# A change to a kernel

A Trainium2 kernel in raw Bass. Each change is traced through the code before it is run; then its result is given, and at the end why.

## The inputs

From the reference program:

~~~python
D_MODEL = 1024
BATCH = 1
SEQ = 512
DEPTH = 2
DEC_BATCH = 8
DEC_SEQ = 1
PAST_LEN = 1024
PAGE_SIZE = 128
N_MIXERS = 2
N_NSA_LAYERS = (DEPTH + 1) // 2
N_SSM_LAYERS = DEPTH // 2
N_HEADS = 16
HEAD_DIM = 64
N_KV_HEADS = 4
GROUP = N_HEADS // N_KV_HEADS
CMP_BLOCK = 32
CMP_STRIDE = 16
CMP_RATIO = CMP_BLOCK // CMP_STRIDE
SEL_BLOCK = 64
TOP_N = 16
WINDOW = 512
Q_CHUNK = 64
ROPE_THETA = 10000.0
Q_W = N_HEADS * HEAD_DIM
KV_W = N_KV_HEADS * HEAD_DIM
IN_W = Q_W + 6 * KV_W + 3 * N_HEADS
SSM_GROUP = 16
SSM_GROUPS = D_MODEL // SSM_GROUP
SSM_STATE = 64
D_FF = 4 * D_MODEL
EPS = 1e-6
NEG = -1e30
FORCE = 1e9
kernel_name = 'nsa_s5_hybrid_decoder_step'
~~~

The reference program's inputs, by name, type and shape:

~~~text
x_prompt: float32 [1, 512, 1024]
x_sample: float32 [8, 1, 1024]
cache_kv_cmp: float32 [1, 80, 128, 2, 4, 64]
cache_kv_sel: float32 [1, 80, 128, 2, 4, 64]
cache_kv_win: float32 [1, 8, 512, 2, 4, 64]
state_ssm: float32 [1, 8, 2, 64, 64]
page_table: int32 [8, 8]
norm_g: float32 [2, 4, 1024]
mlp_w1: float32 [2, 1024, 4096]
mlp_w2: float32 [2, 4096, 1024]
nsa_w_in: float32 [1, 1024, 2608]
nsa_w_o: float32 [1, 1024, 1024]
nsa_cmp_w1: float32 [1, 2, 2048, 64]
nsa_cmp_w2: float32 [1, 2, 64, 64]
nsa_cmp_pe: float32 [1, 2, 32, 64]
s5_a_re: float32 [1, 64, 64]
s5_a_im: float32 [1, 64, 64]
s5_log_dt: float32 [1, 64]
s5_b_re: float32 [1, 64, 64, 16]
s5_b_im: float32 [1, 64, 64, 16]
s5_c_re: float32 [1, 64, 16, 64]
s5_c_im: float32 [1, 64, 16, 64]
s5_d: float32 [1, 1024]
s5_w_glu: float32 [1, 1024, 1024]
s5_b_glu: float32 [1, 1024]
~~~

## The kernel

This version passes the check below. Parts that the changes do not touch are left out, as marked.

~~~python
from contextlib import ExitStack, contextmanager
import numpy as np
import concourse.bass as bass
from concourse import mybir
F32 = mybir.dt.float32
I32 = mybir.dt.int32
ACT = mybir.ActivationFunctionType
ALU = mybir.AluOpType
AX = mybir.AxisListType
P = 128
D = 1024
SEQ = 512
NB = 8
T = SEQ + NB
HALF = T // 2
KD = D // P
QT = SEQ // P
DFF = 4 * D
KF = DFF // P
NH, HD, NKV, GRP = 16, 64, 4, 4
KVW = NKV * HD
ROW = 2 * KVW
PAST, PAGE = 1024, 128
# ... lines 24 to 26 left out
STRIDE = 16
# ... lines 28 to 36 left out
G, CH, NS = 64, 16, 64
GP = G // 2
L = 8
NCH = SEQ // L
# ... lines 41 to 71 left out
class Core:
# ... lines 73 to 77 left out
    def place(self, name, shape, offset, dt=F32):
        return self.nc.alloc_sbuf_tensor_at(name, shape, dt, offset=self.base + offset)
    def sem(self, name):
        self.sems.append(self.nc.alloc_semaphore(name=name))
        return self.sems[-1]
# ... lines 83 to 91 left out
def rows_of(t):
    return P if t < QT else NB
CK = 8
NG = 512
# ... lines 96 to 101 left out
def stage_out_mlp(c, layer, w_mix, x, y, places, first, tables):
    nc, ps = c.nc, c.psum
# ... lines 104 to 119 left out
    filled, up_done, step_done, last_filled = (c.sem(f"{name}_{s}") for s in ("bank_filled", "up_product_done", "down_product_done", "last_bank_filled"))
# ... lines 121 to 134 left out
        at = (layer * 4 + which) * KD + k
# ... lines 136 to 159 left out
        at = q % 2 * P
        return w[(3 + q // 2) % 2], at, NG // 2 + at
    def down_slot(d):
        at = d % 2 * (NG // 2)
# ... lines 164 to 177 left out
    with nc.Block() as block:
# ... lines 179 to 221 left out
        def _(pe):
            def start_bank(n):
                if 8 <= n < A_FILLS + 8:
                    pe.wait_ge(mix_kept, n - 7)
                if 12 <= n < A_FILLS:
                    pe.wait_ge(tables.c_kept, n - 11)
                if n == A_FILLS + 5:
                    pe.wait_ge(h_read, 1)
            def product(n, s, k, src, kk, last):
# ... lines 231 to 406 left out
        def _(act):
# ... lines 408 to 453 left out
            for h in range(2):
                for i in range(4 * h, 4 * h + 4):
                    act.wait_ge(filled, A_FILLS + i + 1)
# ... lines 457 to 459 left out
            for q in range(PAIRS):
# ... lines 461 to 464 left out
                nc.scalar.copy(p1_up, ps[:, U1, 0:HALF]).then_inc(up_kept, 1)
                for e in range(4):
# ... lines 467 to 471 left out
                    elif e == 3:
                        tables.all_stored(act)
                        nc.scalar.copy(late_t[1][:], up_t[:, 2]).then_inc(t_moved, 1)
                        nc.scalar.copy(late_t[0][:, KC:2 * KC], up_t[:, 1]).then_inc(t_moved, 1)
                        nc.scalar.copy(late_t[2][:], up_t[:, 3, 0:KC - 1]).then_inc(t_moved, 1)
                        nc.scalar.copy(late_t[3][:], up_t[:, 3, KC - 1:]).then_inc(t_moved, 1)
                        nc.scalar.copy(late_t[0][:, 0:KC], up_t[:, 0]).then_inc(t_moved, 1)
# ... lines 479 to 484 left out
            for r in range(PASSES):
# ... lines 486 to 488 left out
                nc.scalar.copy(p1_down, ps[:, B1, 0:HALF]).then_inc(p1_kept, 1)
# ... lines 490 to 500 left out
        def _(dve):
            ve = nc.vector
            def add(r, n, h):
# ... lines 504 to 517 left out
            def h_square_read(h):
                dve.wait_ge(h_summed, h + 1)
                ve.tensor_scalar(hrs[:, h], ps[:, H_BANKS[h], 0:HALF], EPS, None, ALU.add).then_inc(h_read, 1)
# ... lines 521 to 523 left out
            def join(r, h, s0, s1):
                for s in range(s0, s1):
# ... lines 526 to 528 left out
                    if 1 <= s <= KD:
                        k = s - 1
                        dve.wait_ge(scaled[r], h * KD + k + 1)
                        ve.tensor_add(c.hT[:, k, cols(h)], c.hT[:, k, cols(h)], y[:, k, cols(h)]).then_inc(joined[r], 1)
# ... lines 533 to 703 left out
def stage_glu_mlp(c, layer, w_mix, x, y, places, first, bias):
    nc, ps = c.nc, c.psum
# ... lines 706 to 717 left out
    filled, up_done, step_done, last_filled = (c.sem(f"{name}_{s}") for s in ("bank_filled", "up_product_done", "down_product_done", "last_bank_filled"))
# ... lines 719 to 733 left out
        at = (layer * 4 + which) * KD + k
# ... lines 735 to 753 left out
        at = q % 2 * P
        return w[(3 + q // 2) % 2], at, NG // 2 + at
    def down_slot(d):
        at = d % 2 * (NG // 2)
# ... lines 758 to 761 left out
    with nc.Block() as block:
        @block.sync
        def _(sp):
            for j in range(1, 2 + GROUPS_U):
                if 2 <= j < 5:
                    sp.wait_ge(filled, 8 * (j - 1))
# ... lines 768 to 786 left out
            for kk in range(2):
                half = slice(kk * NG, (kk + 1) * NG)
                for t in (2, 3, 4):
# ... lines 790 to 796 left out
                    sp.dma_start(dst, yr[0:rows_of(t), t, half]).then_inc(y_written, 16)
            sp.wait_ge(y_written, 16 * 8)
        @block.tensor
        def _(pe):
            def start_bank(n):
                if 8 <= n < A_FILLS + 8:
                    pe.wait_ge(mix_kept, n - 7)
                if n == A_FILLS + 5:
                    pe.wait_ge(h_rooted, 1)
            def product(n, s, k, src, kk, last):
# ... lines 807 to 811 left out
                if kk == last:
                    mm.then_inc(filled, 1)
# ... lines 814 to 819 left out
            def part(bank, left, right, fresh, ends, sem):
# ... lines 821 to 978 left out
        def _(act):
# ... lines 980 to 983 left out
            def keep_mix(n):
                act.wait_ge(filled, n + 1)
# ... lines 986 to 991 left out
            def keep_last(h, m):
# ... lines 993 to 995 left out
                nc.scalar.copy(y[:, LAST + m, cols(h)], bank).then_inc(last_kept, 1)
# ... lines 997 to 1005 left out
            def feed(h, k0, k1):
                for k in range(k0, k1):
                    act.wait_ge(joined["mix"], h * KD + k + 1)
                    nc.scalar.mul(x[:, k, cols(h)], c.hT[:, k, cols(h)], gain(2, k)).then_inc(x_ready, 1)
                    if h * KD + k >= 2:
                        act.wait_ge(h_added, h * KD + k - 1)
                    nc.scalar.activation(hsq[:, k % 2], c.hT[:, k, cols(h)], ACT.Square).then_inc(h_squared, 1)
# ... lines 1013 to 1033 left out
            for q in range(PAIRS):
# ... lines 1035 to 1039 left out
                nc.scalar.copy(p1_up, ps[:, B1, 0:HALF]).then_inc(up_kept, 1)
# ... lines 1041 to 1044 left out
            for r in range(PASSES):
# ... lines 1046 to 1048 left out
                nc.scalar.copy(p1_down, ps[:, B1, 0:HALF]).then_inc(p1_kept, 1)
# ... lines 1050 to 1055 left out
            for n in range(4):
                t, kk = n // 2, n % 2
                act.wait_ge(y_turned, n + 1)
                nc.scalar.copy(yr[:, t, kk * NG:(kk + 1) * NG], ps[:, Y_BANKS[t][kk], :]).then_inc(act_kept, 1)
            keep_last(1, 1)
            root("down", 1)
            for n in (0, 1, 2, 3, 5):
                t, kk = n % 3 + 2, n // 3
                act.wait_ge(y_turned, n + 5)
                nc.scalar.copy(yr[0:rows_of(t), t, kk * NG:(kk + 1) * NG], ps[0:rows_of(t), Y_BANKS[t][kk], :]).then_inc(act_kept, 1)
        @block.vector
        def _(dve):
            ve = nc.vector
            def add(r, n, h):
# ... lines 1070 to 1075 left out
            def add_mix(n):
# ... lines 1077 to 1079 left out
                add("mix", n, h)
            def add_down(n):
                add("down", n, n % 4 // 2)
# ... lines 1083 to 1090 left out
            def join(r, h, s0, s1):
                for s in range(s0, s1):
# ... lines 1093 to 1097 left out
                    if 1 <= s <= KD:
                        k = s - 1
                        dve.wait_ge(scaled[r], h * KD + k + 1)
                        ve.tensor_add(c.hT[:, k, cols(h)], c.hT[:, k, cols(h)], y[:, k, cols(h)]).then_inc(joined[r], 1)
# ... lines 1102 to 1126 left out
            def weight_sums(i, half):
# ... lines 1128 to 1131 left out
                if half == 0:
# ... lines 1133 to 1139 left out
                    elif i >= PAIRS + 2:
# ... lines 1141 to 1156 left out
            def hidden_sums(s, half):
                t, k0 = down_t[s % 2], s % NCHUNK * CK
                if half == 0:
                    if s == 1:
                        dve.wait_ge(up_done, 7 * PAIRS)
                    elif s >= 2:
# ... lines 1163 to 1169 left out
            for n in range(4):
                dve.wait_ge(filled, A_FILLS + n + 1)
# ... lines 1172 to 1179 left out
            for n in range(4, 8):
                dve.wait_ge(filled, A_FILLS + n + 1)
# ... lines 1182 to 1208 left out
            for s in range(STEPS):
                r, chunk = divmod(s, NCHUNK)
# ... lines 1211 to 1250 left out
def stage_project(c):
    nc, ps = c.nc, c.psum
    w_in = c.dram["nsa_w_in"][0].rearrange("(k p) n -> p k n", p=P)
    nblk = 5
    HN = NG // 2
    loaded, x_in, g_in = c.sem("const_loaded"), [c.sem(f"x_in{t}") for t in range(QT + 1)], c.sem("g_rows_in")
    turned, h_kept, x_kept, preset = c.sem("x_turned"), c.sem("h_kept"), c.sem("x_kept"), c.sem("x_preset")
    g_turned, g_kept, sel_made = c.sem("g_turned"), c.sem("g_kept"), c.sem("x_sel_made")
    squared, rooted, inverse, diag_made, spread, rs_kept = (c.sem(f"x_{n}") for n in ("squared", "rooted", "inverse", "diag_made", "spread", "rs_kept"))
    tables, s5_in, s5_turned, s5_kept = c.sem("tables_loaded"), c.sem("s5_rows_in"), c.sem("s5_turned"), c.sem("s5_kept")
# ... lines 1261 to 1267 stand in the diff
    def lay(name, shape, offset):
        return nc.alloc_sbuf_tensor_at(name, shape, F32, offset=c.kv_offset + offset)
    xr = lay("x_rows", [P, QT + 1, D], 0)
# ... lines 1271 to 1276 left out
    with ExitStack() as mine:
        w = c.buf("proj_w", [P, 2, KD, NG], ctx=mine)
        wg = c.buf("proj_gate_w", [P, KD, 3 * NH], ctx=mine)
        tmp = c.buf("proj_tmp", [P, T], ctx=mine)
        swapped = [tmp, c.buf("q_swapped", [P, T], ctx=mine)]
        rope_t = c.buf("rope_t", [P, 2, T], ctx=mine)
        rs_tok = c.buf("rs_tok", [P, 2, QT + 1], ctx=mine)
        sel = c.buf("x_sel", [P, NB], ctx=mine)
        old = c.qz[:, 0].rearrange("p a b x -> p (a b x)")
        rs = old[:, 0:T]
        parts = old[:, 2 * P * 4:2 * P * 4 + NG]
        rope = c.qz[:, 1, 1].rearrange("p b x -> p (b x)")[:, 0:(QT + 1) * HD].rearrange("p (t i d) -> p t i d", i=2, d=HD // 2)
        nq, nrow = 2 * KD, 3 * (QT + 1)
# ... lines 1290 to 1299 stand in the diff
                sp.dma_start(c.ident[:], c.dram["c_ident"]).then_inc(loaded, 16)
                sp.dma_start(g_rows[:], c.dram["norm_g"].rearrange("l w (k p) -> (l w k) p", p=P)).then_inc(g_in, 16)
                for t in range(QT):
                    sp.dma_start(xr[:, t, :], c.dram["x_prompt"][0, t * P:(t + 1) * P, :]).then_inc(x_in[t], 16)
                sp.dma_start(xr[0:NB, QT, :], c.dram["x_sample"][:, 0, :]).then_inc(x_in[QT], 16)
                for h in range(2):
                    sp.dma_start(w[:, 0, :, h * HN:(h + 1) * HN], w_in[:, :, h * HN:(h + 1) * HN]).then_inc((half_landed, landed[0])[h], 16)
                sp.dma_start(rope_t[:], c.dram["c_ropeT"]).then_inc(table_landed, 16)
                sp.dma_start(w[:, 1], w_in[:, :, bass.ts(1, NG)]).then_inc(landed[1], 16)
                sp.dma_start(rope[:], c.dram["c_rope"]).then_inc(table_landed, 16)
                for i, name in enumerate(("s5_a_re", "s5_a_im")):
# ... lines 1311 to 1315 left out
                for b, name in ((c.causal[:], "c_causal"), (c.cmask[:], "c_cmask"), (c.own[:], "c_own"),
                                (c.group[:], "c_group"), (c.over[:], "c_over"), (c.blk[:], "c_blk"),
                                (c.sign[:], "c_sign")):
# ... lines 1319 to 1324 stand in the diff
                        sp.wait_ge(roped, m - 1)
                    for to in range(4):
                        src = to ^ 1
                        sp.dma_start(swapped[m % 2][32 * to:32 * to + 32, :], c.qT[32 * src:32 * src + 32, m, :]).then_inc(swap_landed[m % 2], 16)
                for j in range(2, nblk):
                    for m in ((0, 1, 2), (3, 4, 5, 6), (7,))[j - 2]:
# ... lines 1331 to 1344 stand in the diff
                            dst = c.dram[f"{names[b]}_sample"][0, :, 0].rearrange("t s h d -> t (s h d)")
                        else:
                            dst = c.dram["kv_win_sample"][0, :, WIN - 1].rearrange("t s h d -> t (s h d)")
                        sp.dma_start(dst, c.kv[0:rows_of(t), t, b, :]).then_inc(written, 16)
                c.kv_written = (written, 16 * nrow)
# ... lines 1350 to 1362 stand in the diff
                        nc.tensor.matmul(ps[:, 7, t * P:(t + 1) * P], c.ones[:], diag[:, t, :], start=True, stop=True)
                    nc.tensor.matmul(ps[:, 6, 0:NB], c.ones[0:NB, :], diag[0:NB, QT, 0:NB], start=True, stop=True).then_inc(spread, 1)
                pe.wait_ge(loaded, 16)
                pe.wait_ge(g_in, 16)
                nc.tensor.transpose(ps[:, 4, 0:8 * KD], g_rows[:], c.ident[0:8 * KD, 0:8 * KD]).then_inc(g_turned, 1)
                for i in range(2 * (QT + 1)):
                    t, kk = i // 2, i % 2
                    n = rows_of(t)
                    if kk == 0:
                        pe.wait_ge(x_in[t], 16)
                    if i >= 4:
                        pe.wait_ge(h_kept, i - 3)
# ... lines 1375 to 1382 left out
                for j in range(2):
                    if j == 1:
                        pe.wait_ge(landed[1], 16)
                    for m in range(4):
                        if j == 0 and m % 2 == 0:
                            pe.wait_ge((half_landed, landed[0])[m // 2], 16)
                        for h in range(2):
                            if step == 1:
                                pe.wait_ge(x_kept, 2 * (QT + 1))
                            if step == 2:
                                pe.wait_ge(h_kept, 2 * (QT + 1))
                            for k in range(KD):
                                start_bank(k)
                                mm = nc.tensor.matmul(ps[:, bank_of(step), 0:HALF], w[:, j, k, m * P:(m + 1) * P],
                                                      c.xT[:, k, h * HALF:(h + 1) * HALF],
                                                      start=(k == 0), stop=(k == KD - 1))
                            mm.then_inc(filled, 1)
                            step += 1
                        if j * 4 + m == 1:
                            spread_rs()
                    pe.drain().then_inc(block_read, 1)
                pe.wait_ge(s5_in, 16 * 7)
                pe.wait_ge(rs_kept, 1)
                for i in range(2):
                    nc.tensor.transpose(ps[:, 6, i * P:i * P + G], a_g[:, i].rearrange("g d n -> g (d n)"), c.ident[0:G, 0:G])
# ... lines 1408 to 1448 stand in the diff
                for i in range(2 * (QT + 1)):
                    t, kk = i // 2, i % 2
                    n = rows_of(t)
                    act.wait_ge(x_kept, i + 1)
                    nc.scalar.copy(c.hT[:, kk * 4:kk * 4 + 4, t * P:t * P + n],
                                   ps[:, i % 4, :].rearrange("p (k t) -> p k t", k=4)[:, :, 0:n]).then_inc(h_kept, 1)
                for t in range(QT + 1):
                    n = rows_of(t)
# ... lines 1457 to 1459 left out
                act.wait_ge(squared, QT + 1)
                nc.scalar.activation(stat[:, 1, 0:QT], stat[:, 0, 0:QT], ACT.Sqrt, scale=1.0 / D, bias=c.eps[:]).then_inc(rooted, 1)
                nc.scalar.activation(stat[0:NB, 1, QT:], stat[0:NB, 0, QT:], ACT.Sqrt, scale=1.0 / D, bias=c.eps[0:NB]).then_inc(rooted, 1)
# ... lines 1463 to 1486 stand in the diff
                def linked(ins):
                    nonlocal links
# ... lines 1489 to 1495 left out
                nc.vector.tensor_reduce(sel[:], c.ident[:].rearrange("p (q b) -> p b q", q=4)[:, 32 - NB:], AX.X, ALU.add).then_inc(sel_made, 1)
                dve.wait_ge(g_kept, 1)
                for i in range(2 * (QT + 1)):
                    t, kk = i // 2, i % 2
                    n = rows_of(t)
                    dve.wait_ge(turned, i + 1)
                    nc.vector.tensor_mul(c.xT[:, kk * 4:kk * 4 + 4, t * P:t * P + n],
# ... lines 1503 to 1505 left out
                for rows, ts in ((slice(0, P), slice(0, QT)), (slice(0, NB), slice(QT, QT + 1))):
                    nc.vector.reciprocal(rs_tok[rows, 0, ts], stat[rows, 1, ts]).then_inc(inverse, 1)
                dve.wait_ge(inverse, 2)
                for rows, ts in ((slice(0, P), slice(0, QT)), (slice(0, NB), slice(QT, QT + 1))):
                    nc.vector.tensor_scalar(rs_tok[rows, 1, ts], rs_tok[rows, 0, ts], -1.0, None, ALU.mult).then_inc(inverse, 1)
                for t in range(QT + 1):
                    n = rows_of(t)
                    nc.vector.tensor_scalar(diag[0:n, t, 0:n], c.ident[0:n, 0:n], rs_tok[0:n, 0, t:t + 1], None, ALU.mult).then_inc(diag_made, 1)
                def rope_q(m):
                    dve.wait_ge(swap_landed[m % 2], 64 * (m // 2 + 1))
# ... lines 1516 to 1523 stand in the diff
                        dve.wait_ge(filled, step + 1)
                        nc.vector.tensor_mul(c.qT[:, m, cols], ps[:, bank_of(step), 0:HALF], rs[:, cols]).then_inc(q_kept, 1)
# ... lines 1526 to 1531 stand in the diff
                dve.wait_ge(s5_turned, 1)
# ... lines 1533 to 1544 stand in the diff
                        k = c.kv[0:n, t, b, 0:KVW].rearrange("p (h s d) -> p h s d", s=2, d=HD // 2)
                        tv = tmp[0:n, 0:KVW].rearrange("p (h s d) -> p h s d", s=2, d=HD // 2)
                        def table(i, heads):
                            return rope[0:n, t, i, :].unsqueeze(1).to_broadcast([n, heads, HD // 2])
                        linked(nc.vector.tensor_mul(tv[:, :, 0, :], k[:, :, 1, :], table(1, NKV)))
                        linked(nc.vector.tensor_mul(tv[:, :, 1, :], k[:, :, 0, :], table(1, NKV)))
                        for s in range(2):
# ... lines 1552 to 1558 stand in the diff
    c.cmp_w1 = c.buf("cmp_w1", [P, 2, STRIDE, 2, HD], ctx=ctx)
    c.cmp_w2 = c.buf("cmp_w2", [HD, 2, 2, HD], ctx=ctx)
    c.cmp_pe_rows = c.buf("cmp_pe_rows", [4 * STRIDE, HD], ctx=ctx)
    c.cmp_w_ready, c.cmp_landed = c.sem("cmp_w_ready"), [c.sem(f"cmp_landed{s}") for s in range(RQ)]
def quad_slot(c, g):
    s = g % RQ
    return c.cmp_raw[:, s] if s < 2 else (c.xT, c.hT)[s // 2 - 1][:, s % 2 * 4:s % 2 * 4 + 4, 0:ROW]
# ... lines 1566 to 1571 left out
def compress_first_loads(c, sp):
    for kv in range(2):
        w = c.dram["nsa_cmp_w1"][0, kv].rearrange("(r t d) e -> r d t e", r=2, d=HD)
        for r in range(2):
            for copy in range(2):
                sp.dma_start(c.cmp_w1[copy * HD:(copy + 1) * HD, kv, :, r], w[r]).then_inc(c.cmp_w_ready, 16)
        for d in range(2):
            sp.dma_start(c.cmp_w2[:, kv, d], c.dram["nsa_cmp_w2"][0, kv]).then_inc(c.cmp_w_ready, 16)
# ... lines 1580 to 1582 left out
def stage_compress(c, cache):
    nc, ps = c.nc, c.psum
    units, quads = NB // 2 + 1, 4
    steps = 2 * units
    w_ready, landed, pe_turned = c.cmp_w_ready, c.cmp_landed, c.sem("cmp_pe_turned")
# ... lines 1588 to 1593 left out
    with ExitStack() as mine:
# ... lines 1595 to 1602 left out
        first = [min(n for n, x in enumerate(turns) if x[0] == i) for i in range(steps)] + [len(turns)]
# ... lines 1604 to 1619 left out
        def empty(eng, copy, n, z):
# ... lines 1621 to 1624 left out
            nq, w = shape_of(i)[0], 4 * PAGE // STRIDE
            for hp in range(2):
                at = hp * nq * w + q * w
                ins = copy(xt[:, i % 2, :, at:at + w].rearrange("p t (j o x) -> p o t j x", j=4, o=2)[:, z],
# ... lines 1629 to 1632 left out
        with nc.Block() as block:
# ... lines 1634 to 1639 left out
            def _(sp):
                for g in range(2, NB * NPAGE // 4):
                    if g == 4:
                        sp.wait_ge(c.h_stored, 16)
# ... lines 1644 to 1649 left out
            def _(pe):
# ... lines 1651 to 1653 left out
                def tail(i):
                    kv = i % 2
                    nq, nb, per, nk = shape_of(i)
# ... lines 1657 to 1659 left out
                    if kv == 0:
# ... lines 1661 to 1665 left out
                def turn(n):
                    i, q = turns[n]
                    u, kv = divmod(i, 2)
                    g = (u - 1) * quads + q
                    if u >= 1 and kv == 0:
                        pe.wait_ge(landed[g % RQ], 64 * (g // RQ + 1))
                    wait_pair(pe, ("turn", n))
                    pair = pair_of(("turn", n))
                    for hp in range(2):
                        cols = slice(kv * KVW + hp * P, kv * KVW + hp * P + P)
                        for j in range(4):
                            src = quad_slot(c, g)[:, j, cols] if u >= 1 else c.kv[:, j, 0, cols]
# ... lines 1678 to 1681 left out
                def product(i, t):
                    nq, nb, per, nk = shape_of(i)
# ... lines 1684 to 1696 left out
                for i in range(steps + 1):
                    done = 0
                    here = range(first[i], first[i + 1]) if i < steps else range(0)
                    for k, n in enumerate(here):
                        turn(n)
                        if i >= 1:
                            upto = STRIDE * (k + 1) // len(here)
                            for t in range(done, upto):
                                product(i - 1, t)
                            done = upto
                    if i >= 1:
                        for t in range(done, STRIDE):
                            product(i - 1, t)
# ... lines 1710 to 1715 left out
            def _(act):
                def finish(i):
                    kv = i % 2
                    nq, nb, per, nk = shape_of(i)
# ... lines 1720 to 1728 left out
                    for z in range(2):
                        bank = ps[HD:P, 4 + i % 2 * 2 + z, 0:2 * nb * per].rearrange("p (a b n) -> p a b n", a=2, b=nb)
                        ins = nc.scalar.activation(t[:, z, :, :, 0:nk], bank[:, :, :, 1:1 + nk], ACT.Identity, bias=bias[HD:P, 1, kv:kv + 1])
# ... lines 1732 to 1736 left out
                for i in range(steps):
                    for n in range(first[i], first[i + 1]):
                        empty(act, nc.scalar.copy, n, 1)
# ... lines 1740 to 1743 left out
            def _(dve):
                new_keys_dve(dve)
                dve.wait_ge(pe_turned, 1)
                for kv in range(2):
                    nc.vector.tensor_copy(xt[0:HD, kv, :, PE0:PE0 + 2], ps[0:HD, 7, kv * 2 * STRIDE:(kv + 1) * 2 * STRIDE].rearrange("p (r t) -> p t r", r=2))\
                        .then_inc(pe_kept, 1)
                def keep_bias(kv):
                    dve.wait_ge(summed, kv + 1)
                    bank = ps[:, 4 + 2 * kv, PE0:PE0 + 2]
                    nc.vector.tensor_copy(bias[HD:P, 0, kv:kv + 1], bank[0:HD, 0:1]).then_inc(bias_done, 1)
                    dve.wait_ge(bias_done, kv + 1)
                    nc.vector.tensor_add(bias[HD:P, 1, kv:kv + 1], bank[HD:P, 1:2], bias[HD:P, 0, kv:kv + 1]).then_inc(bias_kept, 1)
                def copy_out(i):
                    u, kv = divmod(i, 2)
                    nq, nb, per, nk = shape_of(i)
                    dve.wait_ge(out_filled, i + 1)
                    bank = ps[:, pair_of(("tail", i)), :]
                    if kv == 0:
# ... lines 1762 to 1778 left out
                def add(i):
                    nq, nb, per, nk = shape_of(i)
# ... lines 1781 to 1799 left out
def stage_prompt_attention(c, cache):
    nc, ps = c.nc, c.psum
# ... lines 1802 to 1813 left out
    with ExitStack() as mine:
# ... lines 1815 to 1823 left out
        old = c.qT[:].rearrange("p k t -> p (k t)")
# ... lines 1825 to 1840 left out
        with nc.Block() as block:
# ... lines 1842 to 1931 left out
            def _(dve):
# ... lines 1933 to 1938 left out
                def total_c(h):
                    dve.wait_ge(c_exped, h + 1)
                    nc.vector.tensor_reduce(ctot[:, h], rows_k(h), AX.X, ALU.add).then_inc(c_link, 1)
# ... lines 1942 to 1973 left out
                for n in range(NU + LAG):
                    if n < NU:
# ... lines 1976 to 1978 left out
                        for par in range(2):
                            if n >= PR:
                                dve.wait_ge(turned[par], n - PR + 1)
                            nc.vector.tensor_tensor_reduce(pr[:, n % PR, par, 0:w], ps[:, score_bank(n, par), 0:w], c.causal[:, SEQ - w:SEQ], 1.0,
                                                           3e38, ALU.add, ALU.min, low[:, n % PR, par:par + 1]).then_inc(lowered, 1)
# ... lines 1984 to 2009 left out
            def _(act):
                def keep_second(n):
# ... lines 2012 to 2015 left out
                    nc.scalar.copy(dst, src).then_inc(kept[1], 1)
                for n in range(4):
                    kind, a = divmod(n, 2)
                    act.wait_ge(k_kept[0], 2 * (n + 1))
                    for to in range(2):
                        nc.scalar.copy(kT[to * HD:(to + 1) * HD, kind, 2 * a + 1, :], ps[HD:P, n, :]).then_inc(k_kept[1], 1)
# ... lines 2022 to 2025 left out
                for n in range(NU + LAG_PV + 1):
# ... lines 2027 to 2035 left out
                    if n % (4 * QT) == QT - 1 and n < NU:
                        h = n // (4 * QT)
                        act.wait_ge(c_subbed, h + 1)
                        nc.scalar.activation(sc[:, h], sc[:, h], ACT.Exp, scale=-1.0).then_inc(c_exped, 1)
                    if n % (4 * QT) == 2 * QT and n < NU:
                        h = n // (4 * QT)
                        act.wait_ge(c_turned, h + 1)
                        nc.scalar.copy(pcT[:, h, :], ps[:, 7, :]).then_inc(c_kept, 1)
                    if n >= LAG_PV and (n - LAG_PV) % (2 * QT) == 0 and n > LAG_PV:
                        hp = (n - LAG_PV) // (2 * QT) - 1
                        act.wait_ge(o_filled, 2 * (hp + 1))
                        nc.scalar.copy(c.oT[:, hp, 0:SEQ], ps[:, 7, :]).then_inc(o_kept, 1)
            @block.gpsimd
            def _(pool):
# ... lines 2050 to 2056 left out
                for n in range(NU):
# ... lines 2058 to 2060 left out
                    for par in range(2):
                        gate = (2 * hp + par) * 3 + 1 + kind
                        ve.tensor_scalar(pr[:, n % PR, par, 0:w], pr[:, n % PR, par, 0:w], tot[:, n % PR, par:par + 1],
                                         c.gates[:, i, gate:gate + 1], ALU.mult, ALU.mult).then_inc(scaled[par], 1)
            @block.sync
            def _(sp):
                cache.read_table(sp, "sp")
                sp.wait_ge(c.h_stored, 16)
# ... lines 2069 to 2074 left out
def sample_query_parts(c):
    nc, ps = c.nc, c.psum
    cleared, put, gates_out, k_turned = c.sem("sq_cleared"), c.sem("sq_put"), c.sem("sq_gates"), c.sem("sq_k_turned")
    k_kept = c.sem("sq_k_kept")
    def pool_part(pool):
        for b in range(NB):
            pool.dma_start(c.gates_s[b * NH:(b + 1) * NH, :],
                           c.gates[b:b + 1, QT, :].rearrange("o (h w) -> o h w", w=3)).then_inc(gates_out, 16)
        nc.gpsimd.memset(c.qz[:], 0.0).then_inc(cleared, 1)
        pool.wait_ge(cleared, 1)
        for which, src in enumerate((c.qT, c.qrT)):
            flat = c.qz[:, which].rearrange("p a b x -> p a (b x)")
            for t in range(KD):
                a, kv2 = t // 4, t // 2 % 2
                for par in range(2):
# ... lines 2090 to 2092 left out
                    nc.gpsimd.tensor_copy(dst, src[par * HD:(par + 1) * HD, t, SEQ:T]).then_inc(put, 1)
        pool.wait_ge(gates_out, 16 * NB)
    def pe_part(pe):
        for which in range(2):
# ... lines 2097 to 2106 left out
class SampleCache:
# ... lines 2108 to 2113 left out
        self.k_landed = [[[c.sem(f"sa_k_landed_{j}_{part}_{e}") for e in ("sp", "pool")] for part in range(3)] for j in range(2)]
# ... lines 2115 to 2125 left out
        at = 16 * {(0, 1): 0, (1, 2): 1, (1, 0): 2, (1, 1): 3}[j, part] + 4 * q
        return self.more[:, at:at + 4]
    def v_slots(self, b, n):
        region, at = divmod(b * NC_S + 4 * n, 16)
# ... lines 2130 to 2137 left out
        at = b * NPAGE + j
# ... lines 2139 to 2151 left out
    def window_keys(self, eng, j, q, e):
        eng.dma_start(self.k_slots(j, 2, q), self.win[2 * q + j, :, :, 0:KVW]).then_inc(self.k_landed[j][2][e], 16)
# ... lines 2154 to 2163 left out
    def rows_values(self, eng, b, turned):
        for n in range(3):
# ... lines 2166 to 2168 left out
            if n == 0:
                eng.dma_start(dst, self.win[b, :, :, KVW:]).then_inc(self.v_landed[b], 16)
# ... lines 2171 to 2173 left out
def stage_sample_attention(c, cache):
    nc, ps = c.nc, c.psum
# ... lines 2176 to 2181 left out
    low_ready, exped, weighed = ([c.sem(f"sa_{x}_{w}") for w in ("cmp", "win", "sel")] for x in ("low", "exped", "weighed"))
    imp_in, imp_out, o_done, o_kept, o_rows = (c.sem(f"sa_{x}") for x in ("imp_in", "imp_out", "o_done", "o_kept", "o_rows"))
    p_turned, p_kept = ([c.sem(f"sa_p_{x}_{w}") for w in ("cmp", "win", "sel")] for x in ("turned", "kept"))
    with ExitStack() as mine:
        cache.more = c.buf("sa_more", [P, 72, KVW], ctx=mine)
        kT = c.buf("sa_kT", [P, KT, 512], ctx=mine)
        old = c.qz[:, 0].rearrange("p a b x -> p (a b x)")
# ... lines 2189 to 2205 left out
        with nc.Block() as block:
            @block.sync
            def _(sp):
# ... lines 2209 to 2215 left out
                sp.dma_start(c.hT[:].rearrange("p k t -> p (k t)"), c.scratch_h).then_inc(c.h_back, 16)
# ... lines 2217 to 2327 left out
            def keep(eng, copy, n):
# ... lines 2329 to 2331 left out
                copy(kT[:, n % KT, :], ps[:, 3 + n % 3, :]).then_inc(kept[n % 2], 1)
# ... lines 2333 to 2434 left out
        c.h_stored = c.sem("h_stored")
        c.kv_offset = (c.nc.sbuf_base + 31) // 32 * 32
        c.kv = c.buf("kv", [P, QT + 1, 3, ROW], ctx=outer)
        c.gates = c.buf("gates", [P, QT + 1, 3 * NH], ctx=outer)
        c.gates_s = c.buf("gates_s", [P, 3], ctx=outer)
        c.qz = c.buf("qz", [P, 2, 2, NB, P], ctx=outer)
# ... lines 2441 to 2469 left out
        self.eng, self.sem, self.n = eng, c.sem(name), 0
# ... lines 2471 to 2474 left out
class SsmTables:
    def __init__(self, c):
        nc = c.nc
        self.c, at = c, c.place
# ... lines 2479 to 2563 left out
        at = (L - 1 - t) * CH
# ... lines 2565 to 2573 left out
        c, nc, ps = self.c, self.c.nc, self.c.psum
# ... lines 2575 to 2580 left out
    def pe_tables(self, pe, k):
        c, nc, ps = self.c, self.c.nc, self.c.psum
# ... lines 2583 to 2588 left out
        for q in range(QK):
            for i in range(2):
                for w in range(2):
                    rows = slice(w * NS, (w + 1) * NS)
                    mm = nc.tensor.matmul(ps[32 * q:32 * q + CH, 4 + w, 0:LC], self.bq[rows, i, k * QK + q, :],
                                          self.m[rows, s, i, q, 0:L].rearrange("p e c -> p (e c)"), start=(i == 0), stop=(i == 1),
                                          tile_position=(w * NS, 32 * q))
# ... lines 2596 to 2612 left out
        nc, ps = self.c.nc, self.c.psum
# ... lines 2614 to 2624 left out
        nc, ps = self.c.nc, self.c.psum
# ... lines 2626 to 2632 left out
        nc, ps = self.c.nc, self.c.psum
# ... lines 2634 to 2727 left out
    def pool(self, pool, mix_done, up_done):
# ... lines 2729 to 2762 left out
        def product(out, x, i, powers, j, qs, n):
# ... lines 2764 to 2811 left out
class Ssm:
    def __init__(self, c, tables, joined, h_squared, y_scaled, rooted):
        at = c.place
# ... lines 2815 to 2859 left out
    def pe(self, pe):
        c, nc, ps, ut, z, tz = self.c, self.c.nc, self.c.psum, self.ut, self.z, self.tz
        U = 0
        Z = (2, 4, 2, 6, 4, 2, 6, 6)
        S = (6, 4, 2, 6, 4, 2, 6, 6)
# ... lines 2865 to 2872 left out
        def turn_u(k):
# ... lines 2874 to 2876 left out
            for b in range(2):
# ... lines 2878 to 2882 left out
                nc.tensor.matmul(ps[NCH:YCOLS, U + b, edge], c.hT[:, k, SEQ:T], c.ident[:], start=True, stop=True,
                                 tile_position=(0, NCH)).then_inc(self.x_turned, 1)
# ... lines 2885 to 3022 left out
        c, nc, ps = self.c, self.c.nc, self.c.psum
# ... lines 3024 to 3098 left out
        c, nc, ps, rot, rs = self.c, self.c.nc, self.c.psum, self.c.rot, self.rs
        t2, xs = self.t2, self.xs
        Z = (2, 4, 2, 6, 4, 2, 6, 6)
        S = (6, 4, 2, 6, 4, 2, 6, 6)
# ... lines 3103 to 3150 left out
        for i, at in enumerate((P - CH, 0)):
# ... lines 3152 to 3209 left out
def program(nc, dram):
    with ExitStack() as ctx:
# ... lines 3212 to 3225 left out
        c.hT = c.buf("hT", [P, KD, T])
        c.xT = c.buf("xT", [P, KD, T])
        c.pages = c.buf("pages", [1, NB * NPAGE], I32)
        c.base = (nc.sbuf_base + 31) // 32 * 32
        c.scratch_h = nc.dram_tensor("scratch_h", (P, KD * T), F32, kind="Internal").ap()
# ... lines 3231 to 3271 left out
~~~

## The check

Each version is built for the chip and then run in the instruction-level simulator with its race detector on. The run must end, and the outputs must be finite and agree with the reference within bounds. A version can fail by a data race, a semaphore race, a deadlock, NaN or inf, wrong values, a read of memory that it has not written, or a refusal by the build. The simulator fills memory that was never written with NaN and refuses most reads of bytes that still belong to an earlier tile.

## Change 1, to the kernel above

~~~diff
--- before.py
+++ after.py
@@ -1261,7 +1261,11 @@
     half_landed = c.sem("proj_w_half_landed")
     landed = [c.sem(f"proj_w_landed{s}") for s in range(2)]
     gate_landed, table_landed = c.sem("proj_gate_w_landed"), c.sem("proj_table_landed")
-    block_read, filled, freed = c.sem("proj_block_read"), c.sem("proj_bank_filled"), c.sem("proj_bank_freed")
+    block_read, filled = c.sem("proj_block_read"), c.sem("proj_bank_filled")
+    x_summed, w_summed = c.sem("proj_x_summed"), c.sem("proj_w_summed")
+    kv_filled, kv_joined, kv_scaled = c.sem("proj_kv_filled"), c.sem("proj_kv_joined"), c.sem("proj_kv_scaled")
+    first_copied, row_filled, row_kept = c.sem("proj_first_copied"), c.sem("proj_row_filled"), c.sem("proj_row_kept")
+    gates_filled, gates_kept = c.sem("proj_gates_filled"), c.sem("proj_gates_kept")
     q_kept, roped = (c.sem(f"proj_{x}") for x in ("q_kept", "q_roped"))
     swap_landed = [c.sem(f"proj_swap_landed{s}") for s in range(2)]
     link, written, parts_kept, parts_summed = c.sem("proj_link"), c.sem("proj_written"), c.sem("proj_parts_kept"), c.sem("proj_parts_summed")
@@ -1290,10 +1294,20 @@
         ORDER_KV = (1, 2, 0)
         def bank_of(n):
             return (n + 4) % 6
-        def freed_of(i, t):
-            return i * (QT + 1) + t + 1 if i < 2 else 2 * (QT + 1) + 2 * t + 1
-        def gate_freed_of(t):
-            return 2 * (QT + 1) + 2 * t + 2
+        KH, TH = KD // 2, SEQ // 2
+        TILES_KV = (2, 3, 4, 0, 1)
+        JOINS = ((0, 1, 2, 5), (1, 1, 3, 1), (2, 1, 4, 2), (3, 2, 5, 3), (1, 1, 5, 3), (2, 2, 6, 4), (1, 1, 7, 5))
+        x_s = c.hT[:].rearrange("p k t -> p (k t)")[:, 0:4 * KH * TH].rearrange("p (s k t) -> p s k t", s=4, k=KH)
+        w_s3 = c.place("proj_w_sums", [P, 3, KH, HN], 0)
+        w_s4 = c.qz[:, 1, 0].rearrange("p b x -> p (b x)").rearrange("p (k n) -> p k n", k=KH)
+        def x_part(a, b):
+            return c.xT[:, b * KH:(b + 1) * KH, a * TH:(a + 1) * TH]
+        def w_part(i, a, b):
+            return w[:, i % 2, a * KH:(a + 1) * KH, b * HN:(b + 1) * HN]
+        def kv_part(b, a, n):
+            return c.kv[:, 2 * a:2 * a + 2, b, n * KVW:(n + 1) * KVW]
+        def kv_bank(n):
+            return ps[:, n, :].rearrange("p (t x) -> p t x", t=2)
         with nc.Block() as block:
             @block.sync
             def _(sp):
@@ -1319,6 +1333,8 @@
                     sp.dma_start(b, c.dram[name]).then_inc(tables, 16)
                 sp.dma_start(c.pages[:], c.dram["page_table"].rearrange("b p -> (b p)")[None, :]).then_inc(tables, 16)
                 sp.dma_start(wg[:], w_in[:, :, nblk * NG:]).then_inc(gate_landed, 16)
+                sp.wait_ge(h_kept, 2 * (QT + 1))
+                sp.dma_start(c.scratch_h, c.hT[:].rearrange("p k t -> p (k t)")).then_inc(c.h_stored, 16)
                 def swap_q(m):
                     sp.wait_ge(q_kept, 2 * (m + 1))
                     if m >= 2:
@@ -1331,14 +1347,12 @@
                         swap_q(m)
                     sp.wait_ge(block_read, j - 1)
                     sp.dma_start(w[:, j % 2], w_in[:, :, bass.ts(2 + ORDER_KV[j - 2], NG)]).then_inc(landed[j % 2], 16)
-                sp.wait_ge(h_kept, 2 * (QT + 1))
-                sp.dma_start(c.scratch_h, c.hT[:].rearrange("p k t -> p (k t)")).then_inc(c.h_stored, 16)
                 sp.wait_ge(tables, 16 * 8)
                 compress_first_loads(c, sp)
                 names = ("kv_cmp", "kv_sel", "kv_win")
                 for i, b in enumerate(ORDER_KV):
-                    for t in range(QT + 1):
-                        sp.wait_ge(roped, 8 + i * (QT + 1) + t + 1)
+                    for n, t in enumerate(TILES_KV):
+                        sp.wait_ge(roped, 8 + i * (QT + 1) + n + 1)
                         if t < QT:
                             dst = c.dram[f"{names[b]}_prompt"][0, 0, t * P:(t + 1) * P].rearrange("t s h d -> t (s h d)")
                         elif b < 2:
@@ -1350,13 +1364,9 @@
             @block.tensor
             def _(pe):
                 step = 0
-                def start_bank(k, ahead=0):
-                    n = step + ahead
-                    if k == 0 and n >= 6:
-                        if n - 6 < nq:
-                            pe.wait_ge(q_kept, n - 5)
-                        else:
-                            pe.wait_ge(freed, n - 5 - nq)
+                def start_bank(k):
+                    if k == 0 and step >= 6:
+                        pe.wait_ge(q_kept, step - 5)
                 def spread_rs():
                     pe.wait_ge(diag_made, QT + 1)
                     for t in range(QT):
@@ -1408,41 +1418,63 @@
                     nc.tensor.transpose(ps[:, 6, i * P + G:i * P + G + GP], a_p[:, i], c.ident[0:GP, 0:GP])
                 nc.tensor.transpose(ps[:, 6, 2 * P:2 * P + KD], b_rows[:], c.ident[0:KD, 0:KD]).then_inc(s5_turned, 1)
                 pe.wait_ge(sel_made, 1)
-                def gate_product(t, n, k, ahead):
-                    start_bank(k, ahead)
-                    mm = nc.tensor.matmul(ps[0:n, bank_of(step + ahead), 0:3 * NH], c.xT[:, k, t * P:t * P + n], wg[:, k, :],
+                gates_made = 0
+                def gate_product():
+                    nonlocal gates_made
+                    t, k = divmod(gates_made, KD)
+                    n = rows_of(t)
+                    mm = nc.tensor.matmul(ps[0:n, 6, t * 3 * NH:(t + 1) * 3 * NH], c.xT[:, k, t * P:t * P + n], wg[:, k, :],
                                           start=(k == 0), stop=(k == KD - 1))
-                    if k == KD - 1:
-                        mm.then_inc(filled, 1)
+                    gates_made += 1
+                    if gates_made == KD * (QT + 1):
+                        mm.then_inc(gates_filled, 1)
+                def kv_product(bank, left, right, gates):
+                    for t in range(2):
+                        for k in range(KH):
+                            mm = nc.tensor.matmul(ps[:, bank, t * KVW:(t + 1) * KVW], left[:, k, t * P:(t + 1) * P], right[:, k, :],
+                                                  start=(k == 0), stop=(k == KH - 1))
+                            if gates:
+                                gate_product()
+                    mm.then_inc(kv_filled, 1)
+                def row_parts(i):
+                    if i >= 1:
+                        pe.wait_ge(parts_kept, i)
+                    for k in range(KD):
+                        q = k % 4
+                        mm = nc.tensor.matmul(ps[32 * q:32 * q + 32, 7, :], c.xT[:, k, T - 32:T], w[:, i % 2, k, :],
+                                              start=(k < 4), stop=(k >= 4), tile_position=(0, 32 * q))
+                    mm.then_inc(parts_summed, 1)
                 pe.wait_ge(gate_landed, 16)
+                pe.wait_ge(s5_kept, 2)
                 for i in range(3):
+                    gates = i == 2
                     pe.wait_ge(landed[i % 2], 16 * (i // 2 + 2))
-                    for t in range(QT):
-                        for k in range(KD):
-                            start_bank(k)
-                            mm = nc.tensor.matmul(ps[:, bank_of(step), :], c.xT[:, k, t * P:(t + 1) * P], w[:, i % 2, k, :],
-                                                  start=(k == 0), stop=(k == KD - 1))
-                            if k == KD - 1:
-                                mm.then_inc(filled, 1)
-                            if i == 2:
-                                gate_product(t, P, k, 1)
-                        step += 2 if i == 2 else 1
-                        if t == 0:
-                            if i >= 1:
-                                pe.wait_ge(parts_kept, i)
-                            for k in range(KD):
-                                q = k % 4
-                                mm = nc.tensor.matmul(ps[32 * q:32 * q + 32, 7, :], c.xT[:, k, T - 32:T], w[:, i % 2, k, :],
-                                                      start=(k < 4), stop=(k >= 4), tile_position=(0, 32 * q))
-                            mm.then_inc(parts_summed, 1)
+                    if i == 0:
+                        pe.wait_ge(q_kept, nq)
+                    else:
+                        pe.wait_ge(row_kept, i)
+                    kv_product(0, x_part(0, 0), w_part(i, 0, 0), False)
+                    row_parts(i)
+                    if i >= 1:
+                        pe.wait_ge(kv_joined, 7 * i)
+                    kv_product(5, x_part(0, 1), w_part(i, 1, 0), gates)
+                    pe.wait_ge(x_summed, 4)
+                    pe.wait_ge(w_summed, 4 * i + 2)
+                    kv_product(1, x_s[:, 1], w_s3[:, 1], gates)
+                    pe.wait_ge(parts_kept, i + 1)
+                    pe.wait_ge(first_copied, i + 1)
+                    nc.tensor.matmul(ps[0:NB, 0, :], sel[:], parts, start=True, stop=True).then_inc(row_filled, 1)
+                    pe.wait_ge(w_summed, 4 * i + 3)
+                    kv_product(2, x_s[:, 2], w_s3[:, 2], gates)
+                    kv_product(3, x_s[:, 0], w_s3[:, 0], gates)
+                    pe.wait_ge(w_summed, 4 * i + 4)
+                    kv_product(4, x_part(1, 1), w_s4, False)
+                    pe.wait_ge(kv_joined, 7 * i + 1)
+                    kv_product(5, x_s[:, 3], w_part(i, 1, 1), False)
                     if i < 2:
                         pe.drain().then_inc(block_read, 1)
-                    start_bank(0)
-                    pe.wait_ge(parts_kept, i + 1)
-                    nc.tensor.matmul(ps[0:NB, bank_of(step), :], sel[:], parts, start=True, stop=True).then_inc(filled, 1)
-                    step += 1
                 for k in range(KD):
-                    gate_product(QT, NB, k, 0)
+                    gate_product()
             @block.scalar
             def _(act):
                 act.wait_ge(preset, 2)
@@ -1463,24 +1495,22 @@
                 act.wait_ge(spread, 1)
                 nc.scalar.mul(rs[:, 0:SEQ], ps[:, 7, :], -SCALE * D)
                 nc.scalar.mul(rs[:, SEQ:T], ps[:, 6, 0:NB], -SCALE * D).then_inc(rs_kept, 1)
-                step = nq
                 act.wait_ge(inverse, 4)
                 for i, b in enumerate(ORDER_KV):
-                    for t in range(QT + 1):
-                        n = rows_of(t)
-                        if t == 1:
-                            if i >= 1:
-                                act.wait_ge(filled, step - 1)
-                            act.wait_ge(parts_summed, i + 1)
-                            nc.scalar.copy(parts, ps[:, 7, :]).then_inc(parts_kept, 1)
-                        act.wait_ge(filled, step + 1)
-                        nc.scalar.mul(c.kv[0:n, t, b, :], ps[0:n, bank_of(step), :], rs_tok[0:n, 0, t:t + 1]).then_inc(freed, 1)
-                        step += 1
-                        if i == 2:
-                            act.wait_ge(filled, step + 1)
-                            nc.scalar.activation(c.gates[0:n, t, :], ps[0:n, bank_of(step), 0:3 * NH], ACT.Exp, scale=rs_tok[0:n, 1, t:t + 1])\
-                                .then_inc(freed, 1)
-                            step += 1
+                    act.wait_ge(kv_filled, 7 * i + 1)
+                    nc.scalar.copy(kv_part(b, 0, 1), kv_bank(0)).then_inc(first_copied, 1)
+                    act.wait_ge(parts_summed, i + 1)
+                    nc.scalar.copy(parts, ps[:, 7, :]).then_inc(parts_kept, 1)
+                    act.wait_ge(row_filled, i + 1)
+                    nc.scalar.mul(c.kv[0:NB, QT, b, :], ps[0:NB, 0, :], rs_tok[0:NB, 0, QT:QT + 1]).then_inc(row_kept, 1)
+                    for at, t in enumerate((2, 3, 0, 1)):
+                        act.wait_ge(kv_joined, 7 * i + 6 + at // 2)
+                        nc.scalar.mul(c.kv[:, t, b, :], c.kv[:, t, b, :], rs_tok[:, 0, t:t + 1]).then_inc(kv_scaled, 1)
+                act.wait_ge(gates_filled, 1)
+                for t in range(QT + 1):
+                    n = rows_of(t)
+                    nc.scalar.activation(c.gates[0:n, t, :], ps[0:n, 6, t * 3 * NH:(t + 1) * 3 * NH], ACT.Exp, scale=rs_tok[0:n, 1, t:t + 1])\
+                        .then_inc(gates_kept, 1)
             @block.vector
             def _(dve):
                 links = 0
@@ -1516,8 +1546,37 @@
                     linked(nc.vector.tensor_mul(swapped[m % 2][:], swapped[m % 2][:], rope_t[:, 1, :]))
                     linked(nc.vector.tensor_mul(c.qrT[:, m, :], c.qT[:, m, :], rope_t[:, 0, :]))
                     nc.vector.tensor_add(c.qrT[:, m, :], c.qrT[:, m, :], swapped[m % 2][:]).then_inc(roped, 1)
+                def sum_x(n):
+                    left = (x_part(1, 0), x_s[:, 0], x_part(0, 0), x_part(0, 1))[n]
+                    right = (x_part(1, 1), x_part(0, 0), x_part(1, 0), x_s[:, 1])[n]
+                    if n == 1:
+                        dve.wait_ge(x_summed, 1)
+                    if n == 3:
+                        dve.wait_ge(x_summed, 2)
+                    nc.vector.tensor_tensor(x_s[:, n], left, right, ALU.add if n == 0 else ALU.subtract).then_inc(x_summed, 1)
+                def sum_w(i):
+                    dve.wait_ge(landed[i % 2], 16 * (i // 2 + 2))
+                    if i >= 1:
+                        dve.wait_ge(kv_filled, 7 * i - 1)
+                    nc.vector.tensor_sub(w_s3[:, 0], w_part(i, 0, 1), w_part(i, 0, 0)).then_inc(w_summed, 1)
+                    dve.wait_ge(w_summed, 4 * i + 1)
+                    nc.vector.tensor_sub(w_s3[:, 1], w_part(i, 1, 1), w_s3[:, 0]).then_inc(w_summed, 1)
+                    nc.vector.tensor_sub(w_s3[:, 2], w_part(i, 1, 1), w_part(i, 0, 1)).then_inc(w_summed, 1)
+                    dve.wait_ge(w_summed, 4 * i + 2)
+                    nc.vector.tensor_sub(w_s4, w_s3[:, 1], w_part(i, 1, 0)).then_inc(w_summed, 1)
+                def join_kv(i, b):
+                    corners = kv_part(b, 0, 0), kv_part(b, 0, 1), kv_part(b, 1, 0), kv_part(b, 1, 1)
+                    dve.wait_ge(first_copied, i + 1)
+                    for n, (out, old, product, bank) in enumerate(JOINS):
+                        if n == 6 and i < 2:
+                            sum_w(i + 1)
+                        dve.wait_ge(kv_filled, 7 * i + product)
+                        if n in (2, 3, 6):
+                            dve.wait_ge(kv_joined, 7 * i + (n if n < 6 else 5))
+                        nc.vector.tensor_tensor(corners[out], corners[old], kv_bank(bank), ALU.subtract if product == 6 else ALU.add).then_inc(kv_joined, 1)
                 dve.wait_ge(rs_kept, 1)
                 dve.wait_ge(table_landed, 32)
+                dve.wait_ge(c.h_stored, 16)
                 for m in range(KD):
                     for h in range(2):
                         step, cols = 2 * m + h, slice(h * HALF, (h + 1) * HALF)
@@ -1526,6 +1585,10 @@
                     if m >= 1:
                         dve.wait_ge(q_kept, 2 * m)
                         rope_q(m - 1)
+                    if 2 <= m < 6:
+                        sum_x(m - 2)
+                    if m == 6:
+                        sum_w(0)
                 dve.wait_ge(q_kept, 2 * KD)
                 rope_q(KD - 1)
                 dve.wait_ge(roped, KD)
@@ -1533,12 +1596,18 @@
                 nc.vector.tensor_copy(c.al[:], ps[:, 6, 0:2 * P].rearrange("p (i x) -> p i x", i=2)[:, :, 0:G + GP]).then_inc(s5_kept, 1)
                 nc.vector.tensor_copy(c.cols[:], ps[:, 6, 2 * P:2 * P + KD]).then_inc(s5_kept, 1)
                 for i, b in enumerate(ORDER_KV):
-                    for t in range(QT + 1):
+                    join_kv(i, b)
+                    for at, t in enumerate(TILES_KV):
                         n = rows_of(t)
-                        dve.wait_ge(freed, freed_of(i, t))
+                        if t == QT:
+                            dve.wait_ge(row_kept, i + 1)
+                        elif t >= 2:
+                            dve.wait_ge(kv_scaled, 4 * i + t - 1)
+                        else:
+                            dve.wait_ge(kv_scaled, 4 * i + t + 3)
                         if b == 0:
                             dve.sem_inc(roped, 1)
-                            dve.wait_ge(freed, gate_freed_of(t))
+                            dve.wait_ge(gates_kept, t + 1)
                             linked(nc.vector.tensor_scalar_add(c.gates[0:n, t, :], c.gates[0:n, t, :], 1.0))
                             linked(nc.vector.reciprocal(c.gates[0:n, t, :], c.gates[0:n, t, :]))
                             continue
@@ -1552,7 +1621,7 @@
                             linked(nc.vector.tensor_mul(k[:, :, s, :], k[:, :, s, :], table(0, NKV)))
                         linked(nc.vector.tensor_sub(k[:, :, 0, :], k[:, :, 0, :], tv[:, :, 0, :]))
                         nc.vector.tensor_add(k[:, :, 1, :], k[:, :, 1, :], tv[:, :, 1, :]).then_inc(roped, 1)
-                        dve.wait_ge(roped, 8 + i * (QT + 1) + t + 1)
+                        dve.wait_ge(roped, 8 + i * (QT + 1) + at + 1)
 RQ = 6
 def compress_buffers(c, ctx):
     c.cmp_raw = c.buf("cmp_raw", [P, 2, 4, ROW], ctx=ctx)
~~~

### Trace

1. Hunks in order.
   - Semaphores: `freed` goes; ten new ones come (`x_summed`, `w_summed`, `kv_*`, `first_copied`, `row_*`, `gates_*`).
   - Helpers: `x_s` is a view of `c.hT`, `w_s3` is placed at base offset 0, `w_s4` is a view of `c.qz[:, 1, 0]`; also `JOINS`, `kv_part`, `kv_bank`.
   - SP: the store of hT moves ahead of the swaps; the output order becomes `TILES_KV`.
   - PE: `start_bank` shrinks. The key/value blocks become seven half-size products in banks 0 to 5, gates go to bank 6, row parts to bank 7, the row to bank 0.
   - ACT: copy of bank 0, parts, row, four scalings, gates at the end.
   - DVE: `sum_x`, `sum_w`, `join_kv`, new waits in the rope loop.

2. Shapes. hT holds 8·520 = 4160 floats; `x_s` takes 4·4·256 = 4096. `w_s4` needs 4·256 = 1024, and `qz[:, 1, 0]` holds 8·128 = 1024. `rs` and `parts` are in `qz[:, 0]` at 0:520 and 1024:1536, `rope` in `qz[:, 1, 1]`, so `w_s4` touches none of them. `kv_part` is [P, 2, 256] and `kv_bank(n)` is [P, 2, 256]. `w_s3` is 3·4·256·4 = 12288 bytes.

3. Does `w_s3` overlap live data? It starts at `c.base`, while `lay` starts at `c.kv_offset`. Were these equal, it would cover kv tiles 0 and 1 exactly (2·6144 bytes). The lines that allocate between the two are left out. The kernel keeps two separate origins, which fits something lying between them. This stays open and cannot be charged as a fault.

4. Is the algebra right? With A as x blocks and B as w blocks: `sum_x` gives S1 = A21+A22, S2 = S1−A11, S3 = A11−A21, S4 = A12−S2. `sum_w` gives T1 = B12−B11, T2 = B22−T1, T3 = B22−B12, T4 = T2−B21. Products in PE order: A11B11 (bank 0), A12B21 (5), S2T2 (1), S3T3 (2), S1T1 (3), A22T4 (4), S4B22 (5).
   Joins: corner 0 = P1 + bank 5. Corner 1 becomes U2 = P1 + S2T2, corner 2 = U2 + S3T3 = U3, corner 3 = U3 + S1T1, corner 1 = U2 + S1T1, corner 2 = U3 − A22T4, corner 1 += S4B22. These are the Winograd forms, sign of product 6 included. The added fp32 rounding is small.

5. Join order on DVE. The Trainium skill says that the drain does not make a same-engine read-after-write safe. n=2 reads corner 1 written by n=1 and waits `kv_joined` 7i+2. n=3 reads corner 2 and waits 7i+3. n=4 reads corner 1 from n=1, already covered. n=5 reads corner 2 from n=2, covered. n=6 reads corner 1 from n=4 and waits 7i+5. n=1 overwrites corner 1 after n=0 read it: a write after a read on a strict FIFO whose next op starts after the pipe empties. The chains in `sum_x` (waits 1, 2) and `sum_w` (4i+1, 4i+2) are guarded likewise.

6. Can hT be overwritten too early? SP waits `h_kept` 10 and stores; DVE waits `c.h_stored` 16 before any q keep, hence before `sum_x`. SP's new wait depends on ACT's `h_kept`, which depends on x transposes and DVE's `x_kept`, none of which needs a swap. `rs_kept` closes over the `squared` and `rooted` work. Sample attention reloads hT from `c.scratch_h`, as before. No cycle.

7. Weight slots. `landed[0]` gets 16 from the second half of block 0, 32 after j=2, 48 after j=4; `landed[1]` gets 16 then 32. `16*(i//2+2)` gives 32, 32, 48 for i = 0, 1, 2. The j=4 load overwrites slot 0 after `block_read` 3, which PE raises after waiting `w_summed` 4, so DVE's reads of that slot are finished too. `sum_w(0)` at m=6 needs the j=2 load, issued after swap 2 (`q_kept` 6, `roped` 1): both are earlier. Closed.

8. Reuse of the sums. `sum_w(1)` waits `kv_filled` 6, `sum_w(2)` waits 13. Products 3 to 6 are the last readers of `w_s3` and `w_s4`; product 7 reads `x_s` slot 3 and w. PE then waits `w_summed` 6, 7, 8 for i=1, and 10, 11, 12 for i=2. Does DVE stopping before n=6 block product 7? Product 7 needs only `kv_joined` 7i+1, raised by n=0. For i=1, `sum_w(2)` needs `landed[0]` 48, which needs `block_read` 3, raised after i=0. No cycle.

9. Banks. At i=0 PE waits `q_kept` 16, which frees banks 0 to 5. Bank 5 is refilled by product 7 after join 0. For i≥1, `kv_joined` 7i precedes its next product 2, and the same wait frees banks 1 to 4. Bank 0: ACT copies it and raises `first_copied`; the row matmul waits for that, ACT reads the row and raises `row_kept`, and product 1 of the next block waits `row_kept` i.
   Bank 7: the first use comes after `rs_kept`; later uses wait `parts_kept` i. `parts` is rewritten only after ACT itself waited `row_filled` for the previous row. Bank 6: the s5 copies are finished by `s5_kept` 2 before any gate. No two engines meet in one bank.

10. Accumulation bits. A start flag clears the whole bank, so two groups open in one bank would break. In `kv_product` t=0 ends before t=1 starts. Gates interleave in another bank and run k=0..7 for one t at a time. Counts: products 2 to 5 of i=2 have 8 slots each, 32 = 4·8; the last loop gives 8 more, 40 = `KD * (QT + 1)`, so `gates_filled` fires once. Closed.

11. s5 order. PE waits `s5_kept` 2 before any kv product; DVE makes it after rope 7, waiting on `s5_turned`, issued by PE earlier. `sum_w(0)` waits only on a DMA whose own waits were met. ACT waits `kv_filled` 7i+1 and `parts_summed` i+1, which PE raises earlier, and its scalings of the block before need at most `kv_joined` 7i, which PE has itself waited for by then, so PE's wait on `parts_kept` i+1 is met. The first kv write also follows the transposes in PE order, which the Trainium skill says complete in program order.

12. Final scaling. After `kv_joined` 7i+6, n=0 to n=5 are done, so corners 2 and 3 are final and tiles 2 and 3 may be scaled. Tiles 0 and 1 wait 7i+7. DVE waits `kv_scaled` 4i+1, +2 for t=2, 3, `row_kept` for t=4, and 4i+3, +4 for t=0, 1, in ACT's order. `roped` runs 8+5i+at+1, and SP uses the same enumeration of `TILES_KV`. Gates are kept in order t=0..4; `gates_kept` t+1 covers each t. ACT reaches them because `kv_joined` 21 comes before the DVE gate waits.

13. Legality. Each join has one PSUM and one SBUF input. Matmuls write at most 512 fp32 columns, fp32 throughout, and GpSimd is not involved. The net growth is nine semaphores; the total is left out.

14. Forecast: every printed dependence closes. The riskiest new access is DVE overwriting hT, closed by `dve.wait_ge(c.h_stored, 16)`. What remains is the unseen occupant of base offset 0, where a conflict would give wrong data or a race. A pass is expected.

Verdict before the run: it passes the check (chance of passing: 79 in 100).

### Result

The version passed the check. It also gave the right result on a Trainium2 chip.

## Why change 1 passed

A near version failed with a data race:

~~~text
RaceCondition: Single-core race (core 0)
READ(kv) without proper synchronization with prior op WRITE(kv) which is DVE instruction #160, but this READ is only synchronized with DVE instructions through #158.
Prior Instruction I-1219 : DVE TensorTensor wait:S[proj_kv_filled]>=19 out=[dt.float32@kv_set+256:[[7680, 128], [1536, 2], [1, 256]]] in=[dt.float32@kv_set+256:[[7680, 128], [1536, 2], [1, 256]], dt.float32@psum_set+1536:[[4096, 128], [1, 512]]] op=AluOpType.add  update:S[proj_kv_joined]++1
[cut]
~~~

From that version to this one:

~~~diff
--- before.py
+++ after.py
@@ -1572,6 +1572,6 @@
                             sum_w(i + 1)
                         dve.wait_ge(kv_filled, 7 * i + product)
-                        if n in (2, 3):
-                            dve.wait_ge(kv_joined, 7 * i + n)
+                        if n in (2, 3, 6):
+                            dve.wait_ge(kv_joined, 7 * i + (n if n < 6 else 5))
                         nc.vector.tensor_tensor(corners[out], corners[old], kv_bank(bank), ALU.subtract if product == 6 else ALU.add).then_inc(kv_joined, 1)
                 dve.wait_ge(rs_kept, 1)
~~~

The easiest place to break is the in-place chain on corner 1 in `join_kv`. `JOINS[4]` is `(1, 1, 5, 3)` and `JOINS[6]` is `(1, 1, 7, 5)`: n=6 reads what n=4 wrote, both on DVE. The Trainium skill states that the per-op drain does not make a same-engine read-after-write safe; a semaphore wait does. Here `dve.wait_ge(kv_joined, 7 * i + (n if n < 6 else 5))` gives 7i+5 at n=6, so joins 0 to 4 have finished.

The near version waited only for n in (2, 3). Its message gives the earlier write: `S[proj_kv_filled]>=19` is 7·2+5, so i=2 and product 5. The output at kv+256 is corner 1 with b=0, and PSUM offset 1536 is bank 3. That is n=4, DVE #160. The cut message does not name the reader; the only wait that the repair adds stands before n=6, so the reader is n=6. "Through #158" fits: the last `kv_joined` wait was at n=3, for 7i+3, which covers n=2, and counting back from #160 makes n=2 #158.

For i=0 and i=1, `sum_w(i + 1)` runs between n=5 and n=6, and its own `w_summed` waits likely ordered n=4 there. At i=2 `if n == 6 and i < 2` skips it, so no semaphore wait stood in; only n=5 runs between the two, and the race detector did not accept that as ordering.

The trace in hindsight. Step 5 decided it: it names n=6 reading corner 1 from n=4 and the wait 7i+5, exactly what the near version lacked. One phrase there is false: "strict FIFO whose next op starts after the pipe empties". The Trainium skill adds that a next op that is not held starts earlier. The phrase served only the overwrite of corner 1 by n=1 after n=0 read it. Step 10 is too wide where it says that a start flag clears the whole bank and that two groups open in one bank would break: the flag clears only the written-bits, and only in the 32-partition quadrants that the matmul writes. `row_parts` itself keeps four groups open in bank 7, one per quadrant; the conclusion for `kv_product` and the gates stands.

Step 14 ranked the overwrite of hT as riskiest; the near run shows the n=6 wait was needed. Step 3 rested on left-out lines about what lies at `c.base` offset 0; the passing run, with its race detector, settles that no harmful overlap was met in the simulator. The chip run separately gave the right result.

To carry over. When a chain of in-place sums on VectorE replaces single writes, list for each read the instruction that last wrote that part and find a semaphore wait covering it. Check the last loop trip separately where a conditional call, here `sum_w`, drops out.
